# A change to a kernel

A Trainium2 kernel in Tile. Each change is traced through the code before it is run; then its result is given, and at the end why.

## The inputs

From the reference program:

~~~python
D_MODEL = 1024
BATCH = 1
SEQ = 256
DEPTH = 2
HY_WIDTH = 512
HY_SHORT = 3
HY_BANDS = 16
HY_EMB = 1 + 2 * HY_BANDS
HY_FILT = 64
HY_TARGET = 1e-2
HY_FAST_PCT = 0.3
HY_SLOW_PCT = 1.5
S5_WIDTH = 512
S5_GROUP = 16
S5_GROUPS = S5_WIDTH // S5_GROUP
S5_STATE = 64
SSD_WIDTH = 1024
SSD_HEADDIM = 64
SSD_HEADS = SSD_WIDTH // SSD_HEADDIM
SSD_GROUPS = 2
SSD_STATE = 128
SSD_CONV = 5
SSD_CHUNK = 128
FFN_HIDDEN = 2816
FFN_CONV = 3
N_BRANCH = 3
EPS = 1e-6
HY_IN = 3 * HY_WIDTH
SSD_BC = SSD_GROUPS * SSD_STATE
SSD_XBC = SSD_WIDTH + 2 * SSD_BC
GATE_COLS = N_BRANCH * D_MODEL
IN_COLS = HY_IN + S5_WIDTH + SSD_WIDTH + SSD_XBC + 2 * SSD_HEADS + GATE_COLS
IN_SPLITS = (HY_IN,
             HY_IN + S5_WIDTH,
             HY_IN + S5_WIDTH + SSD_WIDTH,
             HY_IN + S5_WIDTH + SSD_WIDTH + SSD_XBC,
             HY_IN + S5_WIDTH + SSD_WIDTH + SSD_XBC + 2 * SSD_HEADS)
kernel_name = 'hybrid_hyena_s5_ssd_encoder'
_first_inputs = setup_inputs
~~~

The reference program's inputs, by name, type and shape:

~~~text
x: float32 [1, 256, 1024]
norm_mix: float32 [2, 1024]
w_in: float32 [2, 1024, 7712]
hy_short_w: float32 [2, 3, 1536]
hy_short_b: float32 [2, 1536]
hy_w1: float32 [2, 33, 64]
hy_b1: float32 [2, 64]
hy_freq: float32 [2, 2, 64]
hy_w2: float32 [2, 64, 64]
hy_b2: float32 [2, 64]
hy_w3: float32 [2, 64, 1024]
hy_decay: float32 [2, 1024]
hy_bias: float32 [2, 512]
s5_a_re: float32 [2, 2, 32, 64]
s5_a_im: float32 [2, 2, 32, 64]
s5_log_dt: float32 [2, 2, 32]
s5_b_re: float32 [2, 2, 32, 64, 16]
s5_b_im: float32 [2, 2, 32, 64, 16]
s5_c_re: float32 [2, 2, 32, 16, 64]
s5_c_im: float32 [2, 2, 32, 16, 64]
s5_d: float32 [2, 512]
s5_w_glu: float32 [2, 512, 512]
s5_b_glu: float32 [2, 512]
ssd_conv_w: float32 [2, 5, 1536]
ssd_conv_b: float32 [2, 1536]
ssd_a_log: float32 [2, 2, 16]
ssd_dt_bias: float32 [2, 2, 16]
ssd_d: float32 [2, 16]
ssd_norm: float32 [2, 1024]
p_a: float32 [2, 512, 1024]
p_b: float32 [2, 512, 1024]
p_c: float32 [2, 1024, 1024]
w_out: float32 [2, 1024, 1024]
norm_ffn: float32 [2, 1024]
ffn_up: float32 [2, 1024, 5632]
ffn_conv_w: float32 [2, 3, 5632]
ffn_conv_b: float32 [2, 5632]
ffn_down: float32 [2, 2816, 1024]
norm_final: float32 [1024]
~~~

## The kernel

This version passes the check below. Parts that the changes do not touch are left out, as marked.

~~~python
import math
from contextlib import ExitStack
import numpy as np
import concourse.bass as bass
import concourse.tile as tile
from concourse import mybir
from concourse._compat import with_exitstack
F32 = mybir.dt.float32
F32R = mybir.dt.float32r
I32 = mybir.dt.int32
AF = mybir.ActivationFunctionType
ALU = mybir.AluOpType
PSUM = bass.MemoryType.PSUM
DRAM = bass.MemoryType.DRAM
P = 128
L = 256
D = 1024
KD = 8
HT = 4
XT = 12
FT = 22
EPS = 1e-6
PV = {}
_off = 0
for _name, _n in (("norm_mix", 8), ("hy_w", 36), ("hy_b", 12), ("hy_bias", 4), ("cv_w", 60), ("cv_b", 12),
                  ("ssd_d", 8), ("ssd_norm", 8), ("norm_ffn", 8), ("ff_w", 132), ("ff_b", 44), ("b_glu", 4)):
    PV[_name] = _off
    _off += _n
NPV = _off
CO = {}
# ... lines 31 to 34 left out
NCO = _off
UNITS = {}
_off = 0
for _name, _n in (("xbc", 12), ("s5u", 4), ("hy", 12), ("z", 8), ("ga", 8), ("pa", 4), ("gc", 8), ("pc", 8),
                  ("glu", 2), ("gb", 8), ("pb", 4), ("wout", 8), ("up", 44), ("down", 22)):
    UNITS[_name] = _off
    _off += _n
NUNIT = _off
NFM = 33
RPRI = 20000
RU = 4
RF = 4
FO = ('xzzzzxehszzezeszbesebsbbxxxxehsxhsexhefshshhhhhhhmkcaacdddddldvdvd', 'xezbzesbebzsbsxeexqxxsxxhxhhhehsfzeszhezsshhhhhhmkdzdzadadldvdddv')
GW = ((1, 'a', 0),)
TB = 1
TBO = 0
PR = {'unit': 4000, 'split': 8000, 'hy_w': 8000, 'cv_w': 4000, 'ff_w': 4000, 'ssd': 1000, 'gen': 0, 'run': 20000}
SZ = ()
SX = (1,)
NRAW = 4
NHI = 3
NLO = 4
RSQRT = 1597463007.0
MAGIC = 12582912.0
TWO_PI = 2.0 * math.pi
PI_A = 6.28125
PI_B = 0.0019350051879882812
PI_C = TWO_PI - PI_A - PI_B
PI_F = 3.1415925
@with_exitstack
def encoder(ctx: ExitStack, tc: tile.TileContext, a: dict, out: bass.AP):
    nc = tc.nc
    NL = a["wts"].shape[0]
    pool = lambda name, bufs, **kw: ctx.enter_context(tc.tile_pool(name=name, bufs=bufs, **kw))
    cp = pool("cp", 1)
    wp = pool("wp", 3)
    hp = pool("hp", 1)
    fm = pool("fm", NFM)
    fw = pool("fw", 7)
    sb = pool("sb", 6)
    s5p = pool("s5p", 1)
    sp = pool("sp", 2)
    gp = pool("gp", 1)
    psm = pool("psm", 3, space=PSUM)
# ... lines 79 to 81 left out
    Q = {"S": nc.sync, "A": nc.scalar, "P": nc.gpsimd}
    KTQ, YQ, DKQ, UQ, WQ, RQ = (Q[c] for c in "PAPSSA")
    V, A, T, G = nc.vector, nc.scalar, nc.tensor, nc.gpsimd
    def fmt(name, dt=F32):
        return fm.tile([P, L], dt, tag="fm", name=name)
    def fwt(name, dt=F32):
        return fw.tile([P, 512], dt, tag="fw", name=name)
    def kdt(name):
        return sp.tile([P, 512], F32, tag="R", bufs=3, name=name)
    def sbt(name):
        return sb.tile([P, 512], F32, tag="sb", name=name)
    def s5t(name):
        return s5p.tile([P, L], F32, tag="s5t", bufs=7, name=name)
    def s5w(name):
        return s5p.tile([P, 512], F32, tag="s5w", bufs=5, name=name)
    def ax5(name):
        return ps5.tile([P, 512], F32, tag="p5", name=name)
    def aux(name):
        return psa.tile([P, 512], F32, tag="ax", name=name)
    def mmt(name):
        return psm.tile([P, 512], F32, tag="mm", name=name)
    TAGS = {"a": aux, "5": ax5, "m": mmt}
    def tt(o, x, y, op):
        V.tensor_tensor(out=o, in0=x, in1=y, op=op)
    def stt(o, x, s, y, op0, op1):
        V.scalar_tensor_tensor(out=o, in0=x, scalar=s, in1=y, op0=op0, op1=op1)
    def ts(o, x, s1, s2, op0, op1):
        V.tensor_scalar(out=o, in0=x, scalar1=s1, scalar2=s2, op0=op0, op1=op1)
    def act(o, x, f, **kw):
        A.activation(out=o, in_=x, func=f, **kw)
    MUL, ADD, SUB, MIN, MAX = ALU.mult, ALU.add, ALU.subtract, ALU.min, ALU.max
    cst = cp.tile([P, NCO], F32, name="cst")
    cc = lambda n, w: cst[:, CO[n]:CO[n] + w]
    ident, ones = cc("ident", 128), cc("ones", 128)
    triU, triL = cst[:, CO["tri"]:CO["tri"] + 128], cst[:, CO["tri"] + 128:CO["tri"] + 256]
    dft = cp.tile([P, 3, 512], F32, name="dft")
    pvt = cp.tile([P, NL * NPV], F32, name="pvt")
    xt = [[hp.tile([P, 512], F32, tag=f"xt{c}{hf}", name="xt") for hf in range(2)] for c in range(2)]
    nc.scalar.dma_start(out=cst, in_=a["consts"])
    x0 = [fmt("xg") for m in range(KD)]
    for m in range(KD):
        (nc.sync if m % 2 == 0 else nc.scalar).dma_start(out=x0[m], in_=a["xT"][:, m])
    for c in range(2):
        for hf in range(2):
            nc.scalar.dma_start(out=xt[c][hf], in_=a["xtok"][c, :, hf * 512:(hf + 1) * 512])
    nc.scalar.dma_start(out=pvt, in_=a["pvec"])
    def pv(l, n, i):
        c = l * NPV + PV[n] + i
        return pvt[:, c:c + 1]
    def whole(l, u):
        raw = wp.tile([P, 1024], F32, tag="raw", bufs=NRAW, name="raw")
        WQ.dma_start(out=raw, in_=a["wts"][l, u])
        return raw
    def mac_whole(ps, w, acts):
        for k, x in enumerate(acts):
            T.matmul(ps, lhsT=w[:, k * P:(k + 1) * P], rhs=x, start=k == 0, stop=k == len(acts) - 1)
    def unit(l, u):
        raw = whole(l, u)
        hi = wp.tile([P, 1024], F32R, tag="whi", bufs=NHI, name="whi")
        lo = wp.tile([P, 1024], F32R, tag="wlo", bufs=NLO, name="wlo")
        with tc.high_priority(offset=PR["unit"]):
            A.copy(out=hi, in_=raw)
            tt(lo, raw, hi.bitcast(F32), SUB)
        return hi, lo
    def mac(ps, w, ks, acts, first=True, last=True):
        hi, lo = w
        n = len(ks)
        for i, (k, (xh, xl_)) in enumerate(zip(ks, acts)):
            wh = hi[:, k * P:(k + 1) * P]
            T.matmul(ps, lhsT=wh, rhs=xh, start=first and i == 0, stop=False)
            T.matmul(ps, lhsT=wh, rhs=xl_, start=False, stop=False)
        for i, (k, (xh, xl_)) in enumerate(zip(ks, acts)):
            T.matmul(ps, lhsT=lo[:, k * P:(k + 1) * P], rhs=xh, start=False, stop=last and i == n - 1)
    def mac_tok(ps, w, ks, acts, first, last, apart=False):
        hi, lo = w
        n = len(ks)
        for cs in (((0,), (1,)) if apart else ((0, 1),)):
# ... lines 159 to 163 left out
            for i, k in enumerate(ks):
                for c in cs:
                    T.matmul(ps[c], lhsT=acts[k][0][:, c * P:(c + 1) * P], rhs=lo[:, i * 512:(i + 1) * 512],
                             start=False, stop=last and i == n - 1)
    def tok_half(l, u0, hf, acts, ps):
        n = len(acts) // 2
        for j in range(n):
            mac_tok(ps, unit(l, u0 + hf * n + j), (2 * j, 2 * j + 1), acts, j == 0, j == n - 1, j == n - 1)
    def raw_group(l, us, acts, tiles):
        ps = [t_[:, :L] for t_ in tiles]
        split_ = isinstance(acts[0], tuple)
# ... lines 175 to 183 left out
        return ps
    def scaled(ps, rsb, name):
        o = fmt(name)
        with tc.high_priority(offset=0):
            tt(o, ps, rsb, MUL)
        return o
    def split(src, name, scale=None, hi=None, lo=None):
        with tc.high_priority(offset=PR["split"]):
            return split_(src, name, scale, hi, lo)
    def split_(src, name, scale=None, hi=None, lo=None):
        hi = fmt(name + "h", F32R) if hi is None else hi
        lo = fmt(name + "l", F32R) if lo is None else lo
        if scale is None:
            A.copy(out=hi, in_=src)
            tt(lo, src, hi.bitcast(F32), SUB)
        else:
            act(hi, src, AF.Copy, scale=scale)
            stt(lo, src, scale, hi.bitcast(F32), MUL, SUB)
        return hi, lo
    def small(name, shape=(P, 32)):
        return sp.tile(list(shape), F32, tag="sm", bufs=22, name=name)
    def pair2(name):
        return sp.tile([P, 2], F32, tag="nm", bufs=6, name=name)
    def newton(ms):
        rs, t_ = pair2("rs"), pair2("rt")
        ri = rs.bitcast(I32)
        ts(ri, ms.bitcast(I32), 1, None, ALU.logical_shift_right, ALU.bypass)
        ts(ri, ri, -1.0, RSQRT, MUL, ADD)
        for _ in range(3):
            tt(t_, rs, rs, MUL)
            stt(t_, t_, -0.5, ms, MUL, MUL)
            stt(rs, t_, 1.5, rs, ADD, MUL)
        return rs
    def rows(rs):
        pb = aux("rb")
        for c in range(2):
            T.matmul(pb[:, c * P:(c + 1) * P], lhsT=rs[:, c:c + 1].broadcast_to([P, P]), rhs=ident,
                     start=True, stop=True)
        return pb[:, 0:L]
    class Rms:
        def __init__(self, n, scale):
            self.ps, self.n, self.m, self.scale = aux("ssq"), n, 0, scale
        def add(self, t_):
            with tc.high_priority(offset=RPRI):
                sq = fmt("sq")
                act(sq, t_, AF.Square, scale=self.scale)
                k, n = self.m, self.n
                if k < n - 1:
                    if k == 0:
                        self.acc = sq
                    else:
                        tt(self.acc, self.acc, sq, ADD)
                    sq = self.acc
                if k >= n - 2:
                    for c in range(2):
                        T.matmul(self.ps[:, c:c + 1], lhsT=sq[:, c * P:(c + 1) * P], rhs=ones[:, 0:1],
                                 start=k == n - 2 and c == 0, stop=k == n - 1 and c == 1)
            self.m += 1
        def end(self):
            ms = pair2("ms")
            ts(ms, self.ps[:, 0:2], 1.0 / (P * self.n), EPS, MUL, ADD)
            return rows(newton(ms))
    class Norm:
        def __init__(self, g):
            self.g, self.ssq = g, sp.tile([P, 2, 2], F32, tag="ssq", bufs=2, name="ssq")
            self.xg, self.raw, self.tabs = [None] * KD, [None] * KD, None
        def gain(self, m):
            return cc("g0", 8)[:, m:m + 1] if self.g == (0, "norm_mix") else pv(*self.g, m)
        def square(self, c, hf):
            junk = fwt("junk")
            act(junk, xt[c][hf], AF.Square, accum_out=self.ssq[:, hf, c:c + 1])
        def tile_(self, n, t_, m):
            return hp.tile([P, L], F32 if n == "xg" else F32R, tag=f"{t_}{m}", name=n)
        def pair(self, m, src):
            mix = self.g[1] == "norm_mix"
            hi, lo = (self.tile_("xh", "hx", m), self.tile_("xo", "hl", m)) if mix else (fmt("xh", F32R), fmt("xo", F32R))
            self.raw[m] = (hi, lo)
            if src is None:
                x = self.xg[m] = x0[m]
                V.tensor_scalar_mul(x, x, self.gain(m))
                A.copy(out=hi, in_=x)
                tt(lo, x, hi.bitcast(F32), SUB)
                return
            act(hi, src, AF.Copy, scale=self.gain(m))
            stt(lo, src, self.gain(m), hi.bitcast(F32), MUL, SUB)
        def whole(self, m, src):
            x = self.xg[m] = fmt("xg") if self.g[1] == "norm_mix" else self.tile_("xg", "hx", m)
            act(x, src, AF.Copy, scale=self.gain(m))
        def cols(self):
            ms = pair2("ms")
            tt(ms, self.ssq[:, 0], self.ssq[:, 1], ADD)
            ts(ms, ms, 1.0 / D, EPS, MUL, ADD)
            return newton(ms)
    def residual(hf, ps, nm):
        with tc.high_priority(offset=RPRI):
            pt = [aux("xT") for _ in range(2)] if nm.g else None
            for c in range(2):
                x = xt[c][hf]
                tt(x, x, ps[c], ADD)
                if nm.g:
                    for i in range(4):
                        o = (i % 2) * L + c * P
                        T.transpose(pt[i // 2][:, o:o + P], x[:, i * P:(i + 1) * P], ident)
            for f in (nm.pair, nm.whole) if nm.g else ():
                for i in range(4):
                    f(4 * hf + i, pt[i // 2][:, (i % 2) * L:(i % 2 + 1) * L])
            for c in range(2):
                nm.square(c, hf)
    def norm(l, nm, dt=None):
        with tc.high_priority(offset=RPRI):
            rs = nm.cols()
            rb = rows(rs)
            rsb = fmt("rsb")
            A.copy(out=rsb, in_=rb)
            res = []
            for m in range(KD):
                h = fmt("hn") if dt is None else hp.tile([P, L], F32, tag=f"hh{m}", name="hn")
                tt(h, nm.xg[m], rsb, MUL)
                if dt is not None:
                    q = m % 4
                    T.matmul(dt[0][32 * q:32 * q + 32, 0:L], lhsT=dt[1][:, m], rhs=h, start=m < 4, stop=m >= 4)
                    res.append(h)
                    continue
                hi = hp.tile([P, L], F32R, tag=f"hh{m}", name="hh")
                lo = hp.tile([P, L], F32R, tag=f"hl{m}", name="hl")
                A.copy(out=hi, in_=h)
                tt(lo, h, hi.bitcast(F32), SUB)
                res.append((hi, lo))
            rsh = sp.tile([P, 2], F32, tag="rsh", bufs=1, name="rsh")
            if dt is not None:
                V.tensor_scalar_mul(rsh, rs, 0.5)
            return res, rsb, rsh
    def proj(l, u, h, name, alt=None):
        ps = (alt or mmt)(name)[:, :L]
        if isinstance(h[0], tuple):
            mac(ps, unit(l, u), range(KD), h)
        else:
            mac_whole(ps, whole(l, u), h)
        return ps
    def conv(ps, l, wn, bn, i, taps, nt, name):
        with tc.high_priority(offset=PR[wn]):
            return conv_(ps, l, wn, bn, i, taps, nt, name)
    def conv_(ps, l, wn, bn, i, taps, nt, name):
        o = fmt(name)
        half = taps // 2
        act(o, ps, AF.Identity, scale=pv(l, wn, half * nt + i), bias=pv(l, bn, i))
        for j in range(taps):
            s = j - half
            if s == 0:
                continue
            lo_, hi_ = max(0, -s), min(L, L - s)
            stt(o[:, lo_:hi_], ps[:, lo_ + s:hi_ + s], pv(l, wn, j * nt + i), o[:, lo_:hi_], MUL, ADD)
        return o
    def reduce_sin(o, y, shape, nm):
        k = fmt("rk")[:, 0:shape[1]]
        r = fmt("rr")[:, 0:shape[1]]
        ts(k, y, 1.0 / TWO_PI, MAGIC, MUL, ADD)
        ts(k, k, MAGIC, None, SUB, ALU.bypass)
        stt(r, k, -PI_A, y, MUL, ADD)
        stt(r, k, -PI_B, r, MUL, ADD)
        stt(r, k, -PI_C, r, MUL, ADD)
        ts(r, r, PI_F, -PI_F, MIN, MAX)
        if o is not None:
            act(o, r, AF.Sin)
        return r
    h2 = cp.tile([P, L], F32, name="h2")
    def features():
        hyf = cp.tile([P, 4], F32, name="hyf")
        nc.scalar.dma_start(out=hyf, in_=a["hyf"])
        zw = fwt("zw")[0:33, 0:L + P]
        nc.scalar.dma_start(out=zw, in_=a["zw"])
        w2 = fmt("w2")[:, 0:64]
        nc.scalar.dma_start(out=w2, in_=a["hy_w2"])
        ps = aux("f1")
        T.matmul(ps[:, :L], lhsT=zw[:, L:L + P], rhs=zw[:, 0:L], start=True, stop=True)
        y1 = fmt("y1")
        ts(y1, ps[:, :L], hyf[:, 0:1], hyf[:, 1:2], ADD, MUL)
        h1 = fmt("h1")
        reduce_sin(h1, y1, [P, L], "f")
        ps = aux("f2")
        for l in range(NL):
            T.matmul(ps[64 * l:64 * l + 64, :L], lhsT=w2[64 * l:64 * l + 64, :], rhs=h1[64 * l:64 * l + 64, :],
                     start=True, stop=True)
        y2 = fmt("y2")
        ts(y2, ps[:, :L], hyf[:, 2:3], hyf[:, 3:4], ADD, MUL)
        reduce_sin(h2, y2, [P, L], "f")
        nc.scalar.dma_start(out=dft, in_=a["dft"])
    def filter_loads(l):
        res = []
        for d in range(2):
            cols = slice(d * 512, (d + 1) * 512)
            w3 = fwt("w3")
            nc.scalar.dma_start(out=w3[64 * l:64 * l + 64], in_=a["hy_w3"][64 * l:64 * l + 64, cols])
            dec = fwt("dec")
            nc.scalar.dma_start(out=dec, in_=a["hy_decay"][l:l + 1, cols].broadcast_to([P, 512]))
            res.append((w3, dec))
        return res
    def hyena_filter(l, loads):
        hk = [[None, None], [None, None]]
        for d in range(2):
            w3, dec = loads[d]
            act(dec, dec, AF.Abs)
            for t in range(2):
                ex = fwt("ex")
                act(ex, dec, AF.Exp, scale=cst[:, CO["negt"] + t:CO["negt"] + t + 1])
                ps = aux("f3")
                T.matmul(ps, lhsT=h2[64 * l:64 * l + 64, t * P:(t + 1) * P], rhs=w3[64 * l:64 * l + 64],
                         start=True, stop=True)
                tt(ex, ps, ex, MUL)
                hk[t][d] = ex
        V.memset(hk[0][1][0:1, :], 0.0)
        asum = None
        for t in range(2):
            for d in range(2):
                ab = fwt("ab")
                act(ab, hk[t][d], AF.Abs)
                if asum is None:
                    asum = ab
                else:
                    tt(asum, asum, ab, ADD)
        ps = aux("ksum")
        for m in range(HT):
            T.matmul(ps[:, m:m + 1], lhsT=asum[:, m * P:(m + 1) * P], rhs=ones[:, 0:1], start=True, stop=True)
        rn = sp.tile([P, HT], F32, tag="rn", name="rn")
        V.reciprocal(out=rn, in_=ps[:, 0:HT])
        hs = []
        for t in range(2):
            hd = fwt("hd")
            tt(hd, hk[t][0], hk[t][1], SUB)
            tt(hk[t][0], hk[t][0], hk[t][1], ADD)
            hs.append((hk[t][0], hd))
        V.memset(hs[0][1][0:1, :], 0.0)
        wf = cst[:, CO["wf"]:CO["wf"] + 1]
        dk = dp.tile([P, 5, 512], F32, tag="dk", bufs=2, name="dk")
        K, kn = {}, {"r0": 0, "s0": 1, "n0": 2, "r1": 3, "s1": 4}
        def save(key):
            DKQ.dma_start(out=dk[:, kn[key]], in_=K[key])
        for key, n, f, which in (("r0", 0, 0, 0), ("ny", 1, 0, 0), ("r1", 0, 1, 0), ("s0", 2, 0, 1), ("s1", 2, 1, 1)):
            ps = aux("kf")
            for t in range(2):
                T.matmul(ps, lhsT=dft[:, n, t * 256 + f * P:t * 256 + (f + 1) * P], rhs=hs[t][which],
                         start=t == 0, stop=t == 1)
            if key == "ny":
                act(K["n0"][0:1], ps[0:1], AF.Copy, scale=1.0 / 512)
                save("n0")
                continue
            K[key] = fwt("K" + key)
            act(K[key], ps, AF.Copy, scale=wf if f == 0 else 2.0 / 512)
            save(key)
            if key == "r0":
                K["n0"] = fwt("Kn0")
                act(K["n0"], ps, AF.Copy, scale=wf)
        return dk, rn
    NG = 32
    s5a = cp.tile([P, 3, NL, NG], F32, name="s5a")
    nc.scalar.dma_start(out=s5a, in_=a["s5a"])
    bbt = [cp.tile([P, 2, 4, 33], F32, name=f"bbt{i}") for i in range(2)]
    for t_ in bbt:
        V.memset(t_, 0.0)
    def cmul(o_r, o_i, xr, xi, yr, yi, t, n):
        t1, t2, t3, t4 = t
        tt(t1, xr, yr, MUL)
        tt(t2, xi, yi, MUL)
        tt(t3, xr, yi, MUL)
        tt(t4, xi, yr, MUL)
        tt(o_r, t1, t2, SUB)
        tt(o_i, t3, t4, ADD)
    def s5_tables(l):
        are, aim, ldt = s5a[:, 0, l], s5a[:, 1, l], s5a[:, 2, l]
# ... lines 453 to 470 left out
        V.reciprocal(out=den, in_=den)
# ... lines 472 to 494 left out
        def powers(name, src):
            o = sp.tile([P, 3, NG, 8], F32, tag=name, bufs=1, name=name)
            v = src.rearrange("p r e g -> p r g e")
            im = s5t("im").rearrange("p (g e) -> p g e", e=8)
            for d, sl in ((im, 1), (o[:, 0], 0)):
                A.copy(out=d[0:64], in_=v[0:64, sl])
                A.copy(out=d[64:P], in_=v[64:P, sl, :, ::-1])
            tt(o[:, 1], o[:, 0], im, ADD)
            tt(o[:, 2], im, o[:, 0], SUB)
            return o
        fj = powers("fj", fp)
        zp = powers("zp", pw)
        rho = sp.tile([P, NG], F32, tag="rho", bufs=2, name="rho")
# ... lines 508 to 523 left out
        for b in range(4):
# ... lines 525 to 537 left out
            dph.append(dp.tile([P, 2, 8, 32], F32, tag=f"dph{b}", bufs=2, name="dph"))
            DKQ.dma_start(out=dph[b], in_=ph)
        return fj, zp, rho, dph
    def s5_gen(l, b, tabs):
        with tc.high_priority(offset=PR["gen"]):
            return s5_gen_(l, b, tabs)
    def s5_gen_(l, b, tabs):
# ... lines 545 to 549 left out
        bc = gp.tile([P, 4, 4, 16], F32, tag="bc", bufs=2, name="bc")
        nc.scalar.dma_start(out=bc, in_=a["s5bc"][l, b])
        bs = gp.tile([P, 2, 4, 16], F32, tag="bs", bufs=2, name="bs")
        tt(bs, bc[:, 0::2], bc[:, 1::2], ADD)
        dd = gp.tile([P, 16], F32, tag="dd", bufs=2, name="dd")
        nc.scalar.dma_start(out=dd, in_=a["s5dd"][l, b])
        Z = gp.tile([P, 2, 4, 9, 16], F32, tag="Z", bufs=2, name="Z")
# ... lines 557 to 563 left out
        t_ = v4("gt")
# ... lines 565 to 567 left out
        t_ = v4("gt")
# ... lines 569 to 585 left out
        t_ = v4("gt")
# ... lines 587 to 589 left out
        t_ = v4("gt")
# ... lines 591 to 606 left out
        drk = dp.tile([P, 144], F32, tag="drk", name="drk")
# ... lines 608 to 616 left out
        return pm, Z, kt, rt, ph
    def s5_run(l, b, gen, U, y):
        with tc.high_priority(offset=PR["run"]):
            return s5_run_(l, b, gen, U, y)
    def s5_run_(l, b, gen, U, y):
        pm, Z, kt, rt, ph = gen
        ps = ax5("S")
# ... lines 624 to 649 left out
        py = ax5("Y")
# ... lines 651 to 658 left out
        yc = s5w("yc")[0:32].rearrange("k (l q c) -> k l q c", l=8, q=4)
# ... lines 660 to 666 left out
    def gelu2(y):
        sq = s5t("gsq")
        act(sq, y, AF.Square, scale=math.sqrt(0.044715))
        stt(sq, sq, 1.0, y, ADD, MUL)
        act(sq, sq, AF.Tanh, scale=math.sqrt(2.0 / math.pi))
        stt(y, sq, 1.0, y, ADD, MUL)
        return y
    def mixers(l, nm):
        wdt = fmt("wdt").rearrange("p (k h) -> p k h", h=32)
        bcs = sp.tile([P, 2, 32], F32, tag="bcs", bufs=1, name="bcs")
# ... lines 677 to 679 left out
        h, rsb, rsh = norm(l, nm, (pd, wdt))
# ... lines 681 to 686 left out
        xr = sp.tile([P, 2, 32], F32, tag="d_xr", bufs=1, name="xr")
        tt(xr, pd[:, 0:64].rearrange("p (c h) -> p c h", c=2), bcs[:, 0:1].broadcast_to([P, 2, 32]), ADD)
        tabs = nm.tabs or s5_tables(l)
        hs = h
        U = sp.tile([P, NG, 34], F32, tag="U", bufs=1, name="U")
# ... lines 692 to 695 left out
        for m in range(HT):
            if m < RU:
                u = scaled(ups[m], rsb, "u")
            else:
                ps = proj(l, UNITS["s5u"] + m, hs, "u")
                u = fmt("u")
                with tc.high_priority(offset=0):
                    A.copy(out=u, in_=ps)
            uv = u.rearrange("p (k j) -> p j k", j=8)
            ub = [s5w("ub")[0:32].rearrange("k (g j c) -> k g j c", g=4, j=8) for _ in range(2)]
            for hf in range(2):
                pj = ax5("uj")
# ... lines 708 to 719 left out
        dh = sp.tile([P, 8], F32, tag="dh", bufs=2, name="dh")
        nh = sp.tile([P, 8], F32, tag="nh", bufs=2, name="nh")
        cd = l * NPV + PV["ssd_d"]
        cn = l * NPV + PV["ssd_norm"]
        V.tensor_scalar_mul(dh, pvt[:, cd:cd + 8], 1.0 if l in SX else 0.5)
        V.tensor_scalar_mul(nh, pvt[:, cn:cn + 8], 1.0 if l in SZ else 0.5)
        g2, X2, BC, hy, ya, yb, xk, flt, gc = [], [None] * 8, [None] * 4, {}, [], [], [], [], []
        S, q = {}, 1.0 if l in SX else 0.25
        merged = [[[None] * 2 for _ in range(2)] for _ in range(2)]
        gen, gp_, gq = [], [], []
        sm = lambda n: sp.tile([P, 2, 32], F32, tag="d_" + n, bufs=1, name=n)
        e, z_, z2, q_, dt, av = (sm(n) for n in ("e", "z_", "z2", "q_", "dt", "av"))
        act(e, xr, AF.Abs)
        act(e, e, AF.Exp, scale=-1.0)
        ts(z2, e, 2.0, None, ADD, ALU.bypass)
        V.reciprocal(out=z2, in_=z2)
        tt(z_, e, z2, MUL)
        tt(z2, z_, z_, MUL)
        ts(q_, z2, 1.0 / 15, None, MUL, ALU.bypass)
        for k in (13, 11, 9, 7, 5, 3):
            stt(q_, q_, 1.0 / k, z2, ADD, MUL)
        stt(q_, q_, 1.0, z_, ADD, MUL)
        V.tensor_scalar_max(xr, xr, 0.0)
        stt(dt, q_, 2.0, xr, MUL, ADD)
        ea = small("ea")
        act(ea, bcs[:, 1], AF.Exp)
        stt(av, dt, -1.0, ea.unsqueeze(1).broadcast_to([P, 2, 32]), MUL, MUL)
        pc = aux("cs")
        for c in range(2):
            T.matmul(pc[0:32, 256 * c:256 * c + 256], lhsT=av[:, c], rhs=cst[:, CO["tri"]:CO["tri"] + 256],
                     start=True, stop=True)
        csr = fwt("csr")[0:32].rearrange("p (c d x) -> p c d x", c=2, d=2)
        A.copy(out=csr, in_=pc[0:32].rearrange("p (c d x) -> p c d x", c=2, d=2))
        drc = dp.tile([2, 16, 2, P], F32, tag="drc", name="drc")
        for d in range(2):
            nc.scalar.dma_start(out=drc[d], in_=csr[16 * d:16 * d + 16, :, d])
        pt = aux("csT")
        for c in range(2):
            for d in range(2):
                T.transpose(pt[:, 32 * (2 * c + d):32 * (2 * c + d) + 32], csr[:, c, d], ident[0:32, 0:32])
        ptv = pt[:, 0:128].rearrange("p (c d h) -> p c d h", c=2, d=2)
        csn = sp.tile([P, 2, 2, 16], F32, tag="csn", bufs=1, name="csn")
        for d in range(2):
            act(csn[:, d], ptv[:, :, d, 16 * d:16 * d + 16], AF.Copy, scale=-1.0)
        ob = small("ob", (P, 2, 16))
        for c in range(2):
            T.matmul(pt[:, 128 + 16 * c:144 + 16 * c], lhsT=ones, rhs=av[:, c, 16 * c:16 * c + 16], start=True,
                     stop=True)
            tt(ob[:, c], pt[:, 128 + 16 * c:144 + 16 * c], csn[:, c, c], ADD)
        dsub = small("dsub", (P, 2, 16))
        tt(dsub, csn[:, 1], csn[:, 0], SUB)
        def z(m):
            ps = proj(l, UNITS["z"] + m, hs, "z")
            th = fmt("thz")
            if l in SZ:
                act(th, ps, AF.Silu)
            else:
                act(th, ps, AF.Tanh, scale=0.5)
                stt(th, th, 1.0, ps, ADD, MUL)
            szs.append(th)
        def s5(b):
            if b % 2 == 0:
                g2.append(sp.tile([P, L], F32, tag="yb5", bufs=4, name="yb"))
            s5_run(l, b, gen[b], U, g2[-1])
            if b % 2:
                gelu2(g2[-1])
        def xbc(i):
            ps = proj(l, UNITS["xbc"] + i, hs, "xbc")
            c = conv(ps, l, "cv_w", "cv_b", i, 5, XT, "cv")
            if l in SX:
                act(c, c, AF.Silu)
                return c
            th = fmt("th")
            act(th, c, AF.Tanh, scale=0.5)
            stt(c, th, 1.0, c, ADD, MUL)
            return c
        def scores():
            for g in range(2):
                Bt, Ct = BC[g], BC[2 + g]
                for c in range(2):
                    ps = aux("sc")
                    T.matmul(ps[:, :L], lhsT=Bt[:, c * P:(c + 1) * P], rhs=Ct, start=True, stop=True)
                    su = sp.tile([P, 3, P], F32, tag=f"su{g}{c}", bufs=1, name="su")
                    dg, of = ps[:, c * P:(c + 1) * P], ps[:, (1 - c) * P:(2 - c) * P]
                    stt(su[:, 0], dg, q, triU, MUL, MUL)
                    stt(su[:, 1], dg, q, triL, MUL, MUL)
                    act(su[:, 2], of, AF.Copy, scale=q)
                    S[g, c] = su
        def filt():
            if l == 0:
                features()
            flt.append(hyena_filter(l, loads or filter_loads(l)))
        def hyena(i):
            ps = proj(l, UNITS["hy"] + (i - 8 if i >= 8 else i if i >= 4 else i + 8), hs, "hy")
            hy[i] = conv(ps, l, "hy_w", "hy_b", i, 3, XT, "hc")
        def hymix():
            dk, rn = flt[0]
            for m in range(HT):
                tt(hy[4 + m], hy[8 + m], hy[4 + m], MUL)
            sT = []
            for t in range(2):
                ps = aux("sT")
                for m in range(HT):
                    T.transpose(ps[:, m * P:(m + 1) * P], hy[4 + m][:, t * P:(t + 1) * P], ident)
                s_ = fwt("sTs")
                A.copy(out=s_, in_=ps)
                sT.append(s_)
            Y = {}
            for f in range(2):
                pr, pi = aux("Sr"), aux("Si")
                for n, ps in ((0, pr), (1, pi)):
                    for t in range(2):
                        o = t * 256 + f * P
                        T.matmul(ps, lhsT=dft[:, n, o:o + P], rhs=sT[t], start=t == 0, stop=t == 1)
                K = {}
                for k, key in enumerate(("r", "s", "n")[:3 - f]):
                    K[f"{key}{f}"] = kdt("K")
                    DKQ.dma_start(out=K[f"{key}{f}"], in_=dk[:, 3 * f + k])
                K.setdefault("n1", K.get("r1"))
                yr, yi, t1 = fwt("Yr"), fwt("Yi"), fwt("Yt")
                tt(yr, pr, K[f"r{f}"], MUL)
                tt(t1, pi, K[f"s{f}"], MUL)
                tt(yr, yr, t1, SUB)
                t1 = fwt("Yt")
                tt(yi, pr, K[f"s{f}"], MUL)
                tt(t1, pi, K[f"n{f}"], MUL)
                tt(yi, yi, t1, ADD)
                Y[f], Y[2 + f] = yr, yi
            for m in range(HT):
                ps = aux("yh")
                for f in range(4):
                    T.matmul(ps[:, :L], lhsT=Y[f][:, m * P:(m + 1) * P],
                             rhs=dft[:, 2 * (f // 2), (f % 2) * 256:(f % 2) * 256 + 256], start=f == 0, stop=f == 3)
                act(hy[4 + m], hy[4 + m], AF.Copy, scale=pv(l, "hy_bias", m))
                stt(hy[4 + m], ps[:, :L], rn[:, m:m + 1], hy[4 + m], MUL, ADD)
                tt(hy[4 + m], hy[4 + m], hy[m], MUL)
                ya.append(split(hy[4 + m], "ya"))
        def xkeys():
            for c in range(2):
                row = []
                for hf in range(2):
                    ps = aux("xT")
                    for m in range(4):
                        T.transpose(ps[:, m * P:(m + 1) * P], X2[4 * hf + m][:, c * P:(c + 1) * P], ident)
                    xk_ = fwt("xk")
                    act(xk_, ps, AF.Copy, scale=1.0 if l in SX else 0.5)
                    row.append(xk_)
                xk.append(row)
        def gates(branch, hf):
            with tc.high_priority(offset=0):
                ps = [mmt("gt") for _ in range(2)]
                full = (l, branch, hf) in GW
                if full:
                    for j in range(4):
                        w = whole(l, UNITS["g" + branch] + 4 * hf + j)
                        for i in range(2):
                            for c in range(2):
                                T.matmul(ps[c], lhsT=h[2 * j + i][:, c * P:(c + 1) * P], rhs=w[:, i * 512:(i + 1) * 512],
                                         start=j == 0 and i == 0, stop=j == 3 and i == 1)
                else:
                    tok_half(l, UNITS["g" + branch], hf, nm.raw, ps)
                res = []
                for c in range(2):
                    res.append([fmt("thg") for _ in range(2)])
                    for q in range(2):
                        act(res[-1][q], ps[c][:, q * L:(q + 1) * L], AF.Tanh, scale=0.5 if full else rsh[:, c:c + 1])
                return res
        def merge(branch, acts, hf, th=None):
            th = th or gates(branch, hf)
            pp = [TAGS[t_]("pp") for t_ in {"a": "mm", "b": "mm", "c": ("mm", "55")[hf]}[branch]]
            tok_half(l, UNITS["p" + branch], hf, acts, pp)
            for c in range(2):
                for q in range(2):
                    t_ = th[c][q]
                    stt(t_, t_, 1.0, pp[c][:, q * L:(q + 1) * L], ADD, MUL)
                    if branch == "a":
                        merged[hf][c][q] = t_
                    else:
                        tt(merged[hf][c][q], merged[hf][c][q], t_, ADD)
        def ssd_pair(hp_):
            with tc.high_priority(offset=PR["ssd"]):
                ssd_pair_(hp_)
        def ssd_pair_(hp_):
            g = hp_ // 4
            py = aux("py")
            R, heads = [], (2 * hp_, 2 * hp_ + 1)
            for hd in heads:
                R.append(sp.tile([P, 512], F32, tag="R", bufs=3, name="R").rearrange("p (d c x) -> p d c x", d=2, c=2))
                RQ.dma_start(out=R[-1], in_=drc[:, hd:hd + 1].rearrange("d h c x -> h d c x").broadcast_to([P, 2, 2, P]))
            for c in range(2):
                Ms = []
                for hd, R_ in zip(heads, R):
                    M = sp.tile([P, L], F32, tag="M", bufs=3, name="M")
                    Ms.append(M)
                    dg, of = M[:, c * P:(c + 1) * P], M[:, (1 - c) * P:(2 - c) * P]
                    stt(dg, R_[:, 1, c], dsub[:, c, hd:hd + 1], R_[:, 0, c], ADD, MIN)
                    act(dg, dg, AF.Exp, bias=csn[:, 0, c, hd:hd + 1])
                    w_ = sp.tile([P, P], F32, tag="w_", bufs=3, name="w_")
                    act(w_, S[g, c][:, 1], AF.Copy, scale=dt[:, c, 16 + hd:17 + hd])
                    stt(w_, S[g, c][:, 0], dt[:, c, hd:hd + 1], w_, MUL, ADD)
                    tt(dg, w_, dg, MUL)
                    act(of, R_[:, c, 1 - c], AF.Exp, bias=ob[:, c, hd:hd + 1])
                    stt(of, of, dt[:, c, 16 * c + hd:16 * c + hd + 1], S[g, c][:, 2], MUL, MUL)
                for h2_, hd in enumerate(heads):
                    T.matmul(py[64 * h2_:64 * h2_ + 64, :L],
                             lhsT=xk[c][hd // 8][:, (hd % 8) * 64:(hd % 8) * 64 + 64], rhs=Ms[h2_],
                             start=c == 0, stop=c == 1)
            y = X2[hp_]
            stt(y, y, dh[:, hp_:hp_ + 1], py[:, :L], MUL, ADD)
            tt(y, y, szs[hp_], MUL)
        def glu():
            gg = [split(x, "gb", 0.5) for x in g2]
            bh = small("bh", (P, 4))
            cg = l * NPV + PV["b_glu"]
            V.tensor_scalar_mul(bh, pvt[:, cg:cg + 4], 0.5)
            for m in range(HT):
                if m % 2 == 0:
                    w = unit(l, UNITS["glu"] + m // 2)
                ps = mmt("glu")[:, :L]
                mac(ps, w, range(4 * (m % 2), 4 * (m % 2) + 4), gg)
                th = fmt("thb")
                act(th, ps, AF.Tanh, scale=0.5, bias=bh[:, m:m + 1])
                stt(th, th, 1.0, g2[m], ADD, MUL)
                yb.append(split(th, "yb", 0.25))
        fill = {
            "z": [lambda m=m: z(m) for m in range(8)],
            "b": [lambda m=m: BC.__setitem__(m, xbc(8 + m)) for m in range(4)] + [scores],
            "x": [lambda m=m: X2.__setitem__(m, xbc(m)) for m in range(8)],
            "k": [xkeys],
            "f": [filt],
            "h": [lambda i=i: hyena(i) for i in (8, 9, 10, 11, 4, 5, 6, 7, 0, 1, 2, 3)],
            "m": [hymix],
            "v": [lambda f=f: merge("b", yb, f, gq.pop(0) if gq else None) for f in range(2)],
            "a": [lambda f=f: merge("a", ya, f, gp_.pop(0) if gp_ else None) for f in range(2)],
            "p": [lambda f=f: gp_.append(gates("a", f)) for f in range(2)],
            "q": [lambda f=f: gq.append(gates("b", f)) for f in range(2)],
            "l": [glu],
            "c": [lambda f=f: gc.append(gates("c", f)) for f in range(2)],
            "e": [lambda b=b: gen.append(s5_gen(l, b, tabs)) for b in range(8)],
        }
        fill["s"] = [lambda b=b: s5(b) for b in range(8)]
        fill["d"] = [lambda p_=p_: ssd_pair(p_) for p_ in range(8)]
        for t_ in FO[l]:
            fill[t_].pop(0)()
            if t_ == "b" and len(fill[t_]) == 1:
                fill[t_].pop(0)()
        assert not any(v for k_, v in fill.items() if k_ not in "cpq")
        rm = Rms(8, 1.0 if l in SZ else 0.5)
        for x in X2:
            rm.add(x)
        while len(gc) < 2:
            gc.append(gates("c", len(gc)))
        rs = rm.end()
        yc = []
        for m in range(8):
            stt(X2[m], X2[m], nh[:, m:m + 1], rs, MUL, MUL)
            yc.append(split(X2[m], "yc"))
        for hf in range(2):
            merge("c", yc, hf, gc[hf])
        mg = []
        def merged_pairs(ms):
            for m in ms:
                if m % 2 == 0:
                    ps = aux("mT")
                hf, q, r = m // 4, m // 2 % 2, m % 2
                for c in range(2):
                    T.transpose(ps[:, r * L + c * P:r * L + (c + 1) * P], merged[hf][c][q][:, r * P:(r + 1) * P], ident)
                mg.append(split(ps[:, r * L:(r + 1) * L], "mg", 0.5))
        nm = Norm((l, "norm_ffn"))
        wo = [[mmt("wo"), mmt("wo")], [mmt("wo"), ax5("wo")]]
        merged_pairs(range(4))
        for h_ in range(2):
            for hf in range(2):
                for j in (2 * h_, 2 * h_ + 1):
                    if (h_, hf, j) == (0, 1, 1):
                        merged_pairs(range(4, 8))
                    mac_tok(wo[hf], unit(l, UNITS["wout"] + 4 * hf + j), (2 * j, 2 * j + 1), mg, j == 0, j == 3, j == 3)
                if h_:
                    residual(hf, wo[hf], nm)
        return nm
    def ffn_up(l, nm):
        h, rsb, _ = norm(l, nm)
        acts = []
        wide = {}
        VAL = [TAGS[c] for c in "55a"]
        def hi_slot(m):
            if m < 4:
                return sp.tile([P, L], F32R, tag="yb5", bufs=4, name="ach")
            if m < 7:
                return sp.tile([P, L], F32R, tag="M", bufs=3, name="ach")
            if m < 13:
                k, n, tag, bufs, w = (m - 7) // 2, (m - 7) % 2, "R", 3, 512
            elif m < 17:
                k, n, tag, bufs, w = 9, m - 13, "U", 1, 1024
            else:
                return None
            if k not in wide:
                wide[k] = sp.tile([P, w], F32R, tag=tag, bufs=bufs, name="ach")
            return wide[k][:, n * L:(n + 1) * L]
        ups = raw_group(l, [UNITS["up"] + u for u in range(RF)], nm.raw, [(mmt, ax5)[u % 2]("up") for u in range(RF)])
        for m in range(FT):
            r = 2 * m < RF
            ps = scaled(ups[2 * m], rsb, "up") if r else proj(l, UNITS["up"] + 2 * m, h, "up")
            gt = conv(ps, l, "ff_w", "ff_b", m, 3, 2 * FT, "fg")
            act(gt, gt, AF.Silu)
            ps = scaled(ups[2 * m + 1], rsb, "up") if r else proj(l, UNITS["up"] + 2 * m + 1, h, "up", VAL[m % len(VAL)])
            vl = conv(ps, l, "ff_w", "ff_b", FT + m, 3, 2 * FT, "fv")
            tt(gt, gt, vl, MUL)
            acts.append(split(gt, "ac", hi=hi_slot(m)))
        return acts
    def ffn_down(l, acts):
        nm = Norm((l + 1, "norm_mix") if l + 1 < NL else None)
        if TB and nm.g:
            with tc.high_priority(offset=TBO):
                nm.tabs = s5_tables(l + 1)
        for hf in range(2):
            ps = [mmt("dn"), mmt("dn") if hf == 0 else ax5("dn")]
            tok_half(l, UNITS["down"], hf, acts, ps)
            residual(hf, ps, nm)
        return nm
    nm = Norm((0, "norm_mix"))
    with tc.high_priority(offset=RPRI):
        for m in range(KD):
            nm.pair(m, None)
        for c in range(2):
            for hf in range(2):
                nm.square(c, hf)
    for l in range(NL):
        nm = mixers(l, nm)
        acts = ffn_up(l, nm)
        nm = ffn_down(l, acts)
    with tc.high_priority(offset=RPRI):
        gf = [fwt("gf") for _ in range(2)]
        for hf in range(2):
            nc.scalar.dma_start(out=gf[hf], in_=a["nf"][:, hf * 512:(hf + 1) * 512].broadcast_to([P, 512]))
        os_ = {}
        for hf in range(2):
            for c in range(2):
                os_[hf, c] = fwt("o")
                (V if hf == 0 else G).tensor_tensor(out=os_[hf, c], in0=xt[c][hf], in1=gf[hf], op=MUL)
        rs = nm.cols()
        for (hf, c), o in os_.items():
            if hf == c:
                act(o, o, AF.Copy, scale=rs[:, c:c + 1])
            else:
                V.tensor_scalar_mul(o, o, rs[:, c:c + 1])
            (nc.scalar if hf == c else nc.sync).dma_start(out=out[c, :, hf * 512:(hf + 1) * 512], in_=o)
def _constants():
# ... lines 1068 to 1076 left out
    tri = np.triu(np.ones((128, 128)))
    two = lambda m: m.reshape(2, 128, -1).transpose(1, 0, 2).reshape(128, -1)
    negt = -(np.arange(L, dtype=np.float32) / np.float32(L - 1)).reshape(2, 128).T
    wf = np.full((128, 1), 2 / 512.0)
    wf[0] = 1 / 512.0
    sgn = np.repeat([1.0, -1.0], 64)[:, None]
    c = np.concatenate([np.eye(128), np.ones((128, 128)), tri, tri.T, negt, wf, sgn, np.tile(np.eye(32), (4, 1))], 1).astype(np.float32)
# ... lines 1084 to 1089 left out
def _pack(w):
    k, m = w.shape
    return w.reshape(k // P, P, m // P, P).transpose(2, 1, 0, 3)
def _rows(w):
    return w.reshape(-1, 2, P, 2, 512).transpose(3, 0, 2, 1, 4)
def _layout(i):
    NL = i["w_in"].shape[0]
# ... lines 1097 to 1110 left out
        hy, su, z, xb, dt, ga = np.split(w, np.cumsum([1536, 512, 1024, 1536, 32]), axis=1)
        def put(name, arr):
            arr = arr.reshape(-1, P, 1024)
            n = arr.shape[0]
            wts[l, UNITS[name]:UNITS[name] + n] = arr.reshape(n, P, 1024)
# ... lines 1116 to 1132 left out
    rows = lambda v: v.reshape(NL * 64, -1)
# ... lines 1134 to 1142 left out
    bc = np.stack([bt(i["s5_b_re"]), bt(i["s5_b_im"]), ct(i["s5_c_re"]), ct(i["s5_c_im"])], 0)
    bc = bc.transpose(1, 3, 2, 0, 4, 5)
    dd = np.zeros((NL, 8, 4, 32, 16), np.float32)
# ... lines 1146 to 1156 left out
def kernel(**inputs):
# ... lines 1158 to 1164 left out
    for name, v in ins.items():
        arrays[f"in_{name}_dram"] = v
        aps[name] = nc.dram_tensor(f"in_{name}_dram", v.shape, _mybir.dt.from_np(v.dtype), kind="ExternalInput").ap()
    o = nc.dram_tensor("out_0_dram", (2, P, D), F32, kind="ExternalOutput").ap()
# ... lines 1169 to 1174 left out
~~~

## The check

Each version is built for the chip and then run in the instruction-level simulator with its race detector on. The run must end, and the outputs must be finite and agree with the reference within bounds. A version can fail by a data race, a semaphore race, a deadlock, NaN or inf, wrong values, a read of memory that it has not written, or a refusal by the build. The simulator fills memory that was never written with NaN and refuses most reads of bytes that still belong to an earlier tile. Tile gives a tile its slot at its first write; tiles of one tag take their slots in the order in which the code first writes them, while other ready work may be reordered; a deadlock over slots is found when the kernel is built. The race detector takes semaphore waits and drains, with what follows from them, as order. Queue order serves between TensorE's matmuls and transposes, except in the row-tile case below; on another engine it does not order a compute instruction's write after an earlier compute instruction's read, whatever the distance. It also counts as data races, when nothing orders them, two engines on one PSUM bank and 32-partition quadrant, reads included; two matmuls from different row tiles of one tiling mode into one bank and quadrant; and two Pool instructions in which different Q7 cores both read or both write the same 16 partitions, the cores being counted from each operand's start partition. A wait on an engine's compute instruction covers its earlier compute instructions. Most reads of SBUF or PSUM bytes last written under another tensor's name are refused, padding included.

## Change 1, to the kernel above

~~~diff
--- before.py
+++ after.py
@@ -40,15 +40,19 @@
     UNITS[_name] = _off
     _off += _n
 NUNIT = _off
-NFM = 33
+NFM = 32
 RPRI = 20000
 RU = 4
 RF = 4
 FO = ('xzzzzxehszzezeszbesebsbbxxxxehsxhsexhefshshhhhhhhmkcaacdddddldvdvd', 'xezbzesbebzsbsxeexqxxsxxhxhhhehsfzeszhezsshhhhhhmkdzdzadadldvdddv')
 GW = ((1, 'a', 0),)
+SPL = ()
+WARM = 0
+EG = 0
+EM = 1
 TB = 1
 TBO = 0
-PR = {'unit': 4000, 'split': 8000, 'hy_w': 8000, 'cv_w': 4000, 'ff_w': 4000, 'ssd': 1000, 'gen': 0, 'run': 20000}
+PR = {'unit': 4000, 'split': 8000, 'hy_w': 8000, 'cv_w': 4000, 'ff_w': 4000, 'ssd': 1000, 'gen': 0, 'scaled': 2000, 'run': 20000}
 SZ = ()
 SX = (1,)
 NRAW = 4
@@ -118,6 +122,11 @@
     pvt = cp.tile([P, NL * NPV], F32, name="pvt")
     xt = [[hp.tile([P, 512], F32, tag=f"xt{c}{hf}", name="xt") for hf in range(2)] for c in range(2)]
     nc.scalar.dma_start(out=cst, in_=a["consts"])
+    if WARM:
+        wz, wq = sbt("wz"), mmt("warm")
+        V.memset(wz, 0.0)
+        for _ in range(WARM):
+            T.matmul(wq[:, 0:L], lhsT=wz[:, 0:P], rhs=wz[:, 0:L], start=True, stop=True)
     x0 = [fmt("xg") for m in range(KD)]
     for m in range(KD):
         (nc.sync if m % 2 == 0 else nc.scalar).dma_start(out=x0[m], in_=a["xT"][:, m])
@@ -247,6 +256,7 @@
         def __init__(self, g):
             self.g, self.ssq = g, sp.tile([P, 2, 2], F32, tag="ssq", bufs=2, name="ssq")
             self.xg, self.raw, self.tabs = [None] * KD, [None] * KD, None
+            self.gen = []
         def gain(self, m):
             return cc("g0", 8)[:, m:m + 1] if self.g == (0, "norm_mix") else pv(*self.g, m)
         def square(self, c, hf):
@@ -293,7 +303,7 @@
         with tc.high_priority(offset=RPRI):
             rs = nm.cols()
             rb = rows(rs)
-            rsb = fmt("rsb")
+            rsb = sp.tile([P, L], F32, tag="rsb", bufs=1, name="rsb") if dt is not None else fmt("rsb")
             A.copy(out=rsb, in_=rb)
             res = []
             for m in range(KD):
@@ -726,7 +736,7 @@
         g2, X2, BC, hy, ya, yb, xk, flt, gc = [], [None] * 8, [None] * 4, {}, [], [], [], [], []
         S, q = {}, 1.0 if l in SX else 0.25
         merged = [[[None] * 2 for _ in range(2)] for _ in range(2)]
-        gen, gp_, gq = [], [], []
+        gen, gp_, gq = list(nm.gen), [], []
         sm = lambda n: sp.tile([P, 2, 32], F32, tag="d_" + n, bufs=1, name=n)
         e, z_, z2, q_, dt, av = (sm(n) for n in ("e", "z_", "z2", "q_", "dt", "av"))
         act(e, xr, AF.Abs)
@@ -768,8 +778,16 @@
             tt(ob[:, c], pt[:, 128 + 16 * c:144 + 16 * c], csn[:, c, c], ADD)
         dsub = small("dsub", (P, 2, 16))
         tt(dsub, csn[:, 1], csn[:, 0], SUB)
+        def mix(kind, i, u, name):
+            if (l, kind, i) not in SPL:
+                return proj(l, u, hs, name)
+            ps = proj(l, u, nm.raw, name)
+            o = fmt(name)
+            with tc.high_priority(offset=PR["scaled"]):
+                tt(o, ps, rsb, MUL)
+            return o
         def z(m):
-            ps = proj(l, UNITS["z"] + m, hs, "z")
+            ps = mix("z", m, UNITS["z"] + m, "z")
             th = fmt("thz")
             if l in SZ:
                 act(th, ps, AF.Silu)
@@ -784,7 +802,7 @@
             if b % 2:
                 gelu2(g2[-1])
         def xbc(i):
-            ps = proj(l, UNITS["xbc"] + i, hs, "xbc")
+            ps = mix("x", i, UNITS["xbc"] + i, "xbc")
             c = conv(ps, l, "cv_w", "cv_b", i, 5, XT, "cv")
             if l in SX:
                 act(c, c, AF.Silu)
@@ -810,7 +828,7 @@
                 features()
             flt.append(hyena_filter(l, loads or filter_loads(l)))
         def hyena(i):
-            ps = proj(l, UNITS["hy"] + (i - 8 if i >= 8 else i if i >= 4 else i + 8), hs, "hy")
+            ps = mix("h", i, UNITS["hy"] + (i - 8 if i >= 8 else i if i >= 4 else i + 8), "hy")
             hy[i] = conv(ps, l, "hy_w", "hy_b", i, 3, XT, "hc")
         def hymix():
             dk, rn = flt[0]
@@ -955,7 +973,7 @@
             "q": [lambda f=f: gq.append(gates("b", f)) for f in range(2)],
             "l": [glu],
             "c": [lambda f=f: gc.append(gates("c", f)) for f in range(2)],
-            "e": [lambda b=b: gen.append(s5_gen(l, b, tabs)) for b in range(8)],
+            "e": [lambda b=b: gen.append(s5_gen(l, b, tabs)) for b in range(len(nm.gen), 8)],
         }
         fill["s"] = [lambda b=b: s5(b) for b in range(8)]
         fill["d"] = [lambda p_=p_: ssd_pair(p_) for p_ in range(8)]
@@ -974,8 +992,6 @@
         for m in range(8):
             stt(X2[m], X2[m], nh[:, m:m + 1], rs, MUL, MUL)
             yc.append(split(X2[m], "yc"))
-        for hf in range(2):
-            merge("c", yc, hf, gc[hf])
         mg = []
         def merged_pairs(ms):
             for m in ms:
@@ -986,8 +1002,13 @@
                     T.transpose(ps[:, r * L + c * P:r * L + (c + 1) * P], merged[hf][c][q][:, r * P:(r + 1) * P], ident)
                 mg.append(split(ps[:, r * L:(r + 1) * L], "mg", 0.5))
         nm = Norm((l, "norm_ffn"))
+        merge("c", yc, 0, gc[0])
+        if EM:
+            merged_pairs(range(4))
+        merge("c", yc, 1, gc[1])
+        if not EM:
+            merged_pairs(range(4))
         wo = [[mmt("wo"), mmt("wo")], [mmt("wo"), ax5("wo")]]
-        merged_pairs(range(4))
         for h_ in range(2):
             for hf in range(2):
                 for j in (2 * h_, 2 * h_ + 1):
@@ -1027,16 +1048,25 @@
             tt(gt, gt, vl, MUL)
             acts.append(split(gt, "ac", hi=hi_slot(m)))
         return acts
-    def ffn_down(l, acts):
+    def ffn_down(l, acts, os_):
         nm = Norm((l + 1, "norm_mix") if l + 1 < NL else None)
+        if not nm.g:
+            gf = [s5w("gf") for _ in range(2)]
+            for hf in range(2):
+                nc.scalar.dma_start(out=gf[hf], in_=a["nf"][:, hf * 512:(hf + 1) * 512].broadcast_to([P, 512]))
         if TB and nm.g:
             with tc.high_priority(offset=TBO):
                 nm.tabs = s5_tables(l + 1)
+                nm.gen = [s5_gen(l + 1, b, nm.tabs) for b in range(EG)]
         for hf in range(2):
             ps = [mmt("dn"), mmt("dn") if hf == 0 else ax5("dn")]
             tok_half(l, UNITS["down"], hf, acts, ps)
             residual(hf, ps, nm)
+            for c in range(0 if nm.g else 2):
+                os_[hf, c] = sbt("o")
+                tt(os_[hf, c], xt[c][hf], gf[hf], MUL)
         return nm
+    os_ = {}
     nm = Norm((0, "norm_mix"))
     with tc.high_priority(offset=RPRI):
         for m in range(KD):
@@ -1047,16 +1077,8 @@
     for l in range(NL):
         nm = mixers(l, nm)
         acts = ffn_up(l, nm)
-        nm = ffn_down(l, acts)
+        nm = ffn_down(l, acts, os_)
     with tc.high_priority(offset=RPRI):
-        gf = [fwt("gf") for _ in range(2)]
-        for hf in range(2):
-            nc.scalar.dma_start(out=gf[hf], in_=a["nf"][:, hf * 512:(hf + 1) * 512].broadcast_to([P, 512]))
-        os_ = {}
-        for hf in range(2):
-            for c in range(2):
-                os_[hf, c] = fwt("o")
-                (V if hf == 0 else G).tensor_tensor(out=os_[hf, c], in0=xt[c][hf], in1=gf[hf], op=MUL)
         rs = nm.cols()
         for (hf, c), o in os_.items():
             if hf == c:
~~~

### Trace

1. Hunks in order.
 - `NFM` goes from 33 to 32: one 1 KiB slot fewer for tag `fm`. New constants are `SPL=()`, `WARM=0`, `EG=0`, `EM=1`, and a `scaled` key in `PR`.
 - The `WARM` block sits behind a zero count.
 - `Norm` gains `self.gen = []`.
 - In `norm`, the mixer's `rsb` moves from `fm` to a one-slot `sp` tag `rsb`; the FFN's `rsb` stays in `fm`.
 - `gen` starts from `list(nm.gen)`, and the `e` list starts at `len(nm.gen)`.
 - `mix` wraps `proj` for z, xbc and hyena.
 - The c merges move after `Norm((l, "norm_ffn"))`, with `merged_pairs(range(4))` between the two halves.
 - `ffn_down` takes `os_`; the last layer loads `gf` into tag `s5w` and writes the output products into tag `sb`, on Vector only.
 - The old tail block with `fwt` tiles and one GpSimd product is removed.

2. Inactive branches. `if WARM:` is false, so `wz` is never made. `range(EG)` is empty, so `nm.gen` is `[]` and the `e` list still has 8 entries. `(l, kind, i) not in SPL` is always true, so `mix` returns `proj(l, u, hs, name)` as before. These leave the instruction stream unchanged.

3. Mixer `rsb`. It is written by `A.copy(out=rsb, in_=rb)` under its own name before `tt(h, nm.xg[m], rsb, MUL)` and `scaled(ups[m], rsb, "u")`. With one slot, layer 1's write needs layer 0's printed readers to be finished, and those come much earlier. Bytes: 256 × 4 = 1024 added in `sp`, and 1024 removed from `fm`, a net of 0. Does it also lower the `fm` need at every point of the mixer? Only while `rsb` would have been live, which in the printed lines ends with the u projections. A peak later in the mixer gets no relief, so the `fm` tiles near its end need counting.

4. Live `fm` tiles at the `yc` loop. Each `fmt` takes one slot.
 - `X2`: `xbc` returns `c`, made by `conv_` as `o = fmt(name)`. `ssd_pair_` updates it in place, so there are 8 tiles, all alive until their split.
 - `merged`: `merge("a", ...)` stores `merged[hf][c][q] = t_`, where `t_` is a `fmt("thg")` from `gates`. That is 2 × 2 × 2 = 8 tiles, read last by `merged_pairs`.
 - `gc`: each `gates("c", f)` gives 2 × 2 `fmt("thg")` tiles. Two calls make 8, read last by `merge("c", ...)`.
 - Layer 0's order string has two `c` entries. In layer 1, `while len(gc) < 2` makes them. Either way all 8 are written in code before `rs = rm.end()` and so before any `yc` tile.
 The base before the loop is 8 + 8 + 8 = 24. The `sq` tiles of `Rms` are done by `rm.end()`, and the loop's `rs` is PSUM from `rows`.

5. Do other tiles add to this? `ya` and `yb` are consumed by the a and b merges, `szs` by `ssd_pair_`, `BC` by `scores`, and `hy` by `hymix`. All of these can be released, so 24 is the lowest possible base.

6. The loop by hand. `split(X2[m], "yc")` passes no `hi` or `lo`, so `hi = fmt(...)` and `lo = fmt(...)`. Then come `A.copy(out=hi, in_=src)` and `tt(lo, src, hi.bitcast(F32), SUB)`. The source is still being read by the instruction that first writes `lo`, so `X2[m]` cannot release before `lo` owns a slot.
 - m = 0: live 24; hi makes 25, lo makes 26; `X2[0]` then releases, 25.
 - m = 3: live 27; hi 28, lo 29; after release, 28.
 - m = 6: live 30; hi 31, lo 32; after release, 31.
 - m = 7: live 31, namely `X2[7]`, 14 yc tiles, 8 merged and 8 gc. hi makes 32. lo needs a 33rd slot.
 The old constant was 33, which is exactly this peak, so the count agrees with the passing code. The new pool has 32.

7. Can a slot be freed before `lo` of m = 7 is written?
 - `X2[7]` has its last reader in the very `tt` that writes `lo`.
 - yc tiles are read by `tok_half` in both `merge("c", yc, 0, ...)` and `merge("c", yc, 1, ...)`. Each half walks all `acts`, and every gate column needs the full sum. For half 1, the lhsT reads of yc[0] could be early, but its matmuls come after half 0's on the in-order TensorE stream, and half 0's last group reads `yc[7][1]`, the missing `lo`.
 - `gc[0]` tiles are read in place by `stt(t_, t_, 1.0, pp[c]..., ADD, MUL)`, after the accumulation that includes yc[7]. `gc[1]` comes later still.
 - `merged` tiles are updated by the c merge and then read by `merged_pairs`, both behind the same accumulation.
 Every one of the 32 holders waits on that `lo`, and `lo` waits on one of them. Higher priority does not help, since tiles of one tag are first written in code order. The cycle holds in layer 0 already.

8. The merge reorder with `EM=1`. After `merge("c", yc, 0)`, the 4 `gc[0]` tiles release. `merged_pairs(range(4))` then writes 8 `mg` tiles while the 16 yc, 4 `gc[1]` and 8 merged tiles are live: 28 at the start. m = 0 adds 2, reaching 30. Each source merged tile serves two m values (r = 0, 1) and there are two c, so once the transposes of m = 1 are done the two tiles for q = 0 can release: 28, and the split of m = 1 makes 30. m = 2 adds 2, making 32, but the last transposes of the sources `merged[0][c][1]`, those of m = 3, come before the split of m = 3, so they can free first: 30, then 32. This fits exactly, if it is ever reached.

9. Tail. `gf` is DMA-written in `s5w` before the `tt` reads. Four `sbt("o")` tiles fit the 6 `sb` buffers, and each is written on Vector after `residual` has updated `xt`. Operands are all SBUF on partitions 0–127. Whether other users of `sb` hold slots lies in left-out lines. No fault shows here.

10. Weighing. The tail and the moved `rsb` show nothing wrong. The first c-merge stage needs 33 `fm` slots, and the change leaves 32, with all holders behind the blocked write. This does not depend on schedule or data and would be met while slots are allotted in the build. The forecast is a deadlock over slots.

Verdict before the run: it deadlocks (chance of passing: 4 in 100).

### Result

The version deadlocked.

~~~text
DeadlockException: Deadlock detected!
Tile bc_7481 (needed by I-7482, InstDMACopy from kernel.py::561) is waiting for a slot of tag 'bc' (without tag= or offset=, a tile's tag is its name) of pool 'gp' (bufs=2); all of that tag's slots are held by bc_7210, bc_7332.
Tile dd_7485 (needed by I-7486, InstDMACopy from kernel.py::565) is waiting for a slot of tag 'dd' (without tag= or offset=, a tile's tag is its name) of pool 'gp' (bufs=2); all of that tag's slots are held by dd_7214, dd_7336.
Tile glu_3362 (needed by I-3363, InstMatmult from kernel.py::160) is waiting for a slot of tag 'mm' of pool 'psm' (bufs=3); all of that tag's slots are held by glu_3296, glu_3316, glu_3342.
Tile thb_3309 (needed by I-3310, InstActivation from kernel.py::115) is waiting for a slot of tag 'fm' of pool 'fm' (bufs=32); all of that tag's slots are held by cv_1636, cv_1656, cv_1676, cv_1696, cv_1862, cv_2032, cv_757, cv_833, gbh_3272, gbh_3276, gbh_3280, gbh_3284, gbl_3273, gbl_3277, gbl_3281, gbl_3285, thg_2699, thg_2700, thg_2703, thg_2704, thg_2781, thg_2782, thg_2785, thg_2786, thg_2905, thg_2906, thg_2909, thg_2910, thg_3029, thg_3030, thg_3033, thg_3034.
Tile whi_3469 (needed by I-3471, InstTensorCopy from kernel.py::152) is waiting for a slot of tag 'whi' (without tag= or offset=, a tile's tag is its name) of pool 'wp' (bufs=3); all of that tag's slots are held by whi_3338, whi_3433, whi_3451.
Tile raw_3606 (needed by I-3607, InstDMACopy from kernel.py::142) is waiting for a slot of tag 'raw' (without tag= or offset=, a tile's tag is its name) of pool 'wp' (bufs=4); all of that tag's slots are held by raw_3467, raw_3485, raw_3513, raw_3531.
If the tiles on a line above must be live at the same time, raise bufs= for their tag or give some of them another tag.
  line 1191, in kernel: with _tile.TileContext(nc, schedule_with_timeline_sim=True) as tc:
~~~

## Trying a fix

Steps 6 and 7 blame the right line, `NFM = 32`, but the message blocks earlier, in layer 0's `glu`. The 32 `fm` holders are 8 `cv` (`X2`), 16 `thg` (8 merged, 8 `gc`) and 8 `gbh`/`gbl`. `thb_3309` needs a 33rd slot. Its `act` must first read `glu_3296`, one of three `mm` tiles, before `glu_3362` can start and finish the reads of the `gb` pairs. The `bc`, `dd`, `whi` and `raw` lines are likely queues behind this. The last `yb` split and the last `yc` split also peak at 33. One constant serves all these places, so a repair restores 33. To return that 1 KiB, the mixer's `rsb` can share the 1 KiB slots of tag `M`, idle until `ssd_pair_`, instead of owning a tag.

~~~diff
--- before.py
+++ after.py
@@ -41,5 +41,5 @@
     _off += _n
 NUNIT = _off
-NFM = 32
+NFM = 33
 RPRI = 20000
 RU = 4
@@ -304,5 +304,5 @@
             rs = nm.cols()
             rb = rows(rs)
-            rsb = sp.tile([P, L], F32, tag="rsb", bufs=1, name="rsb") if dt is not None else fmt("rsb")
+            rsb = sp.tile([P, L], F32, tag="M", bufs=3, name="rsb") if dt is not None else fmt("rsb")
             A.copy(out=rsb, in_=rb)
             res = []
~~~

With 33 slots `thb` for m = 0 starts, `glu_3362` gets its bank and the eight `gb` tiles release; the later `yb` and `yc` peaks are exactly 33. The moved `merged_pairs` needs at most 32. `rsb` borrows a slot of `M` before any `M` tile is written, and layer 0's `ach` tiles end before layer 1's `rsb`, so no cycle appears. Total space equals the passing kernel's. Left-out users of `sb` or `s5w` in the new tail remain the main risk. Chance of passing: 86 in 100.

The patched version passed the check.

The patched version passed; it was not run on a chip. The patch cures the fault for the check and gives up the smaller `fm` and `rsb`'s own slot. That `rsb` comes "before any `M` tile is written" holds only within a layer: layer 1's `rsb` follows layer 0's `M` and `ach` tiles. `NFM = 33` alone was not run, so whether the move to `M` was needed is not shown. The other waits were called "likely queues" without being traced, and naming users of `sb` and `s5w` guessed at left-out lines.

## Why change 1 failed

The rule comes from the check's description: tiles of one tag are first written in code order, so nothing later in `fm` can overtake the first `thb`, and only a release can help it. Its release chain runs through PSUM, where tag `mm` has 3 buffers for four `glu` tiles. Before the change the 33rd slot broke that circle. Moving `rsb` out saved nothing here, since its printed readers end with the u projections.

On a chip. The build stops while the instructions are being ordered, so no program exists and nothing reaches a chip.

The trace in hindsight. The outcome was reached at the wrong place. Steps 4 to 7 carried the forecast: `NFM = 32` against a peak of 33, but counted in the `yc` loop. The build stops earlier.

Step 10's "would be met" is false for the c-merge stage: the build stopped before it, with no `yc` tile among the holders. Step 5 set `yb` aside as consumed, and the trace did not count `glu`'s own peak of 24 + 8 + 1.

Step 1's "one GpSimd product" is false: `V if hf == 0 else G` with two values of `c` gives two.

The `yc` count of 33 stands if code order is followed, but its deadlock at 32 was not run. Step 7 does not prove it either: its claim that half 1's matmuls come after half 0's is not supported, because Tile may reorder ready work. Half 1 writes tag `p5`, not `mm`, and its matmuls on `yc[0]` and `yc[1]` do not read the missing `lo`. Run early, they could let those tiles release. The patched version keeps that loop in `fm` and passes with 33 slots.

To carry over. When a shared tag loses a slot, count its live tiles at every stage that holds long-lived tiles, including the earlier ones. Where a PSUM tag's buffer count decides when those tiles release, run the two pools together.
